# A change to a kernel

A Trainium2 kernel in Tile. Each change is traced through the code before it is run; then its result is given, and at the end why.

## The inputs

From the reference program:

~~~python
D_MODEL = 1024
BATCH = 1
SEQ = 256
DEPTH = 2
CHUNK = 64
QBLOCK = 64
N_EVEN = (DEPTH + 1) // 2
N_ODD = DEPTH // 2
A_HEADS = 8
A_HEAD_DIM = 64
A_WIDTH = A_HEADS * A_HEAD_DIM
IDX_HEADS = 16
IDX_DIM = 64
TOPK_MAX = 256
REL_BUCKETS = 32
REL_MAX_DIST = 128
B_GROUPS = 8
B_GROUP_DIM = 64
B_WIDTH = B_GROUPS * B_GROUP_DIM
B_CHUNK = 128
C_HEADS = 8
C_KEY_DIM = 128
C_VAL_DIM = 128
C_WIDTH = C_HEADS * C_VAL_DIM
D_FF = 2816
CONV_WIDTH = 3
EPS = 1e-6
AB_SPLITS = (A_WIDTH, A_WIDTH, A_WIDTH, IDX_HEADS * IDX_DIM, IDX_DIM, IDX_HEADS, B_WIDTH, B_WIDTH)
AB_IN = sum(AB_SPLITS)
C_SPLITS = (C_HEADS * C_KEY_DIM, C_HEADS * C_KEY_DIM, C_WIDTH, C_WIDTH)
C_IN = sum(C_SPLITS)
F32 = jnp.float32
DEPTH_2 = 1
DELTA_HEAD_DIM = 128
DELTA_WIDTH = D_MODEL // 2
N_DELTA_HEADS = DELTA_WIDTH // DELTA_HEAD_DIM
SHORT_CONV = 5
POOL_WINDOWS = (2, 4, 8, 16)
N_POOL_GROUPS = len(POOL_WINDOWS)
POOL_WIDTH = D_MODEL - DELTA_WIDTH
POOL_GROUP_DIM = POOL_WIDTH // N_POOL_GROUPS
def setup_inputs(seed=0):
    out = dict(first_inputs(seed))
    for name, value in second_inputs(seed + 1).items():
        if name != "x":
            out[name + "_2"] = value
    return out
def setup_inputs(seed=0):
    import zlib
    import numpy as np
    out = dict(_drawn_inputs(seed))
    spreads = {}
    factors = {'ab_b_s': 4.099,
     'norm_mix_w_2': 3.061,
     'head_norm_w_2': 6.738,
     'pool_scale_2': 3.982,
     'norm_ffn_w_2': 4.169,
     'norm_final_w_2': 2.833}
    for name, (base, spread) in spreads.items():
        noise = np.random.default_rng([zlib.crc32(name.encode()), seed]).standard_normal(out[name].shape)
        drawn = base * np.exp(spread * noise) if base else spread * noise
        out[name] = __import__('jax').numpy.asarray(drawn.astype(out[name].dtype))
    for name, factor in factors.items():
        out[name] = (out[name] * factor).astype(out[name].dtype)
    return out
~~~

## The kernel

This version passes the check below. Parts that the changes do not touch are left out, as marked.

~~~python
from contextlib import ExitStack
import numpy as np
import concourse.bass as bass
import concourse.tile as tile
from concourse import mybir
F32 = mybir.dt.float32
F32R = mybir.dt.float32r
U8 = mybir.dt.uint8
AF = mybir.ActivationFunctionType
OP = mybir.AluOpType
AX = mybir.AxisListType
PSUM = bass.MemoryType.PSUM
# ... lines 13 to 51 left out
class Kernel:
    def __init__(self, ctx, tc, I, out, dbg=None, stop=99):
        self.tc, self.nc, self.I, self.out, self.dbg, self.stop = tc, tc.nc, I, out, dbg, stop
# ... lines 55 to 73 left out
    def load(self, tile_ap, src):
        self.nc.sync.dma_start(tile_ap, src)
    def param(self, tile_ap, src):
        self.nc.gpsimd.dma_start(tile_ap, src)
    def row_bc(self, src_row, n, parts=128):
        return bass.AP(tensor=src_row.tensor, offset=src_row.offset, ap=[[0, parts], [1, n]])
    def gains(self, more=1):
        I = self.I
# ... lines 82 to 84 left out
        while len(self.gain_rows) < min(self.gain_at + 1 + more, len(rows)):
# ... lines 86 to 90 left out
    def blk(self, w2, k0, nk, c0, ncol):
        return {"src": w2[k0 * 128:(k0 + nk) * 128, c0:c0 + ncol].rearrange("(k p) c -> p k c", p=128), "nk": nk, "nc": ncol}
    def plan(self):
        I, u = self.I, []
# ... lines 95 to 99 left out
        def rows(w2, c0, order=(0, 2, 4, 6)):
            for k0 in order[::2]:
                b = self.blk(w2, k0, 4, c0, 512)
# ... lines 103 to 144 left out
    def prepare(self):
        b, k0, k1, c0, c1 = self.units[self.pos + len(self.ready)]
# ... lines 147 to 149 left out
        v = b["v"][:, k0:k1, c0:c1]
        h = self.spl.tile([128, 1024], F32R, name="wh")
        l = self.spl.tile([128, 1024], F32R, name="wl")
        hv = h.rearrange("p (k c) -> p k c", k=k1 - k0)
        lv = l.rearrange("p (k c) -> p k c", k=k1 - k0)
        nc.scalar.copy(hv, v)
# ... lines 156 to 162 left out
    def fetch(self, b):
        t = self.rawp.tile([128, 2048], F32, name="w")
        b["v"] = t[:, : b["nk"] * b["nc"]].rearrange("p (k c) -> p k c", k=b["nk"])
        self.load(b["v"], b["src"])
    def take(self, nk, ncol, final=False):
        while len(self.ready) <= (0 if final else self.ahead) and self.pos + len(self.ready) < len(self.units):
# ... lines 169 to 173 left out
    def split_x(self, h, l, src):
        self.nc.scalar.copy(h, src)
        self.nc.vector.tensor_tensor(l, src, h.bitcast(F32), op=OP.subtract)
# ... lines 177 to 197 left out
    def formA(self, ps, x, k0, first, last, final=False):
        wh, wl = self.take(2, 512, final)
        xh, xl = x
        for u, t in ((0, 0), (1, 0), (0, 1), (1, 1)) if final else ((0, 0), (0, 1), (1, 0), (1, 1)):
                k = k0 + u
# ... lines 203 to 277 left out
    def normT(self, g, i=0, between=()):
# ... lines 279 to 284 left out
        for t, q in self.norm(g, xn, i):
# ... lines 286 to 293 left out
            self.nc.scalar.copy(a, pv)
            late.append((a, b, pv))
        while late:
# ... lines 297 to 299 left out
    def out_steps(self, y, segs):
        ps, seen, out = {}, {}, []
        def step(c, k0, i, last):
            if c not in ps:
                ps[c] = [self.acc(), self.acc()]
            self.formA(ps[c], y[k0], i, c not in seen, last, last and len(ps) == 2 and c == segs[-1][0])
# ... lines 306 to 309 left out
        for n, (c, k0) in enumerate(segs):
            final = all(a != c for a, _ in segs[n + 1:])
            for i in (0, 2):
                out.append(lambda c=c, k0=k0, i=i, last=final and i == 2: step(c, k0, i, last))
        return out
    @staticmethod
    def weave(main, side, rest=0):
        n, m, done = len(main), len(side), 0
        for i, f in enumerate(main):
            f()
            want = min(m, m * (i + 1) // (n - rest))
            while done < want:
# ... lines 322 to 341 left out
        nc, I, per = self.nc, self.I, self.per
# ... lines 343 to 352 left out
    def params(self, pool):
        nc, I, per = self.nc, self.I, self.per
# ... lines 355 to 378 left out
        def conv(l):
            p = self.transposes([stage[:, 4 * l + i, :] for i in range(4)])
            nc.scalar.copy(self.cw[l], four(p)[:, :, :44])
# ... lines 382 to 394 left out
        nc, I = self.nc, self.I
# ... lines 396 to 419 left out
    def mixer_ab(self):
        nc, I, sm = self.nc, self.I, self.sm
        with ExitStack() as st:
            sp = st.enter_context(self.tc.tile_pool(name="s1", bufs=1))
# ... lines 424 to 452 left out
            nc.scalar.copy(bs, bt[:8, :384])
# ... lines 454 to 459 left out
            nc.scalar.copy(kiw, p[:80, :S])
# ... lines 461 to 479 left out
            def index_keys_turned():
                p = self.transposes([dup[:, t].rearrange("p d c -> p (d c)") for t in range(2)])
                nc.scalar.copy(ikT, p[:, :S])
            def bias_part(i):
                p = self.tp()
                nc.tensor.matmul(p, self.flip, brev[:, 2 * i:2 * i + 2, :], start=True, stop=True)
                nc.scalar.copy(bias[:, 2 * i:2 * i + 2, :], p.rearrange("p (a c) -> p a c", a=2))
            def spatial(i):
                if i < 2:
                    p = self.transposes([ws[:, 4 * i + j, :] for j in range(4)])
                    nc.scalar.copy(wsT[:, 4 * i:4 * i + 4, :], p.rearrange("p (a c) -> p a c", a=4))
# ... lines 491 to 580 left out
            def turn(t, q):
                if q == 0:
                    pT[t] = b8()
                for kt in range(t + 1):
                    p = self.transposes([pr[t][:, 4 * q + j, kt * 128:(kt + 1) * 128] for j in range(4)])
                    nc.scalar.copy(pT[t].rearrange("p h (k c) -> p k h c", k=2)[:, kt, 4 * q:4 * q + 4, :],
# ... lines 587 to 596 left out
            def v_done(ps):
                for t in range(2):
                    nc.scalar.copy(vt[:, t, :], ps[t])
# ... lines 600 to 637 left out
            held = []
            main = pairs(qT, 0.125) + pairs(kT) + self.formA_steps(x, v_done)
            main += self.formA_steps(x, held.append) + self.formA_steps(x, held.append)
            self.along(main, {
# ... lines 642 to 645 left out
                11: ((expo, 1, range(4, 8)), (turns[0],), (share, 1, 0)), 12: ((turn, 1, 0), (share, 1, 1)),
                13: ((turn, 1, 1), (expo, 0, range(8))), 14: ((share, 0, 0), (share, 0, 1), (turns[1],)),
                15: ((turn, 0, 0), (turns[2],)), 16: ((turn, 0, 1), (values, 1)), 17: ((values, 0), (turns[3],))})
            gv_done(held[0])
            gu_done(held[1])
# ... lines 651 to 657 left out
        nc, I, sm = self.nc, self.I, self.sm
# ... lines 659 to 716 left out
    def mixer_c(self):
        nc, I, sm = self.nc, self.I, self.sm
        with ExitStack() as st:
            sp = st.enter_context(self.tc.tile_pool(name="s3", bufs=1))
# ... lines 721 to 723 left out
            at = sp.tile([128, 8, 2, 128], F32, name="at")
# ... lines 725 to 727 left out
            for t in range(2):
                for c in range(2):
                    nc.scalar.copy(self.half(t, c), self.sums[c][t])
# ... lines 731 to 756 left out
            def i_done(c):
                def f(ps):
                    for t in range(2):
                        nc.scalar.copy(iv[:, t, c * 512:(c + 1) * 512], ps[t])
                return f
            def gate_done(c):
                def f(ps):
                    for t in range(2):
                        gts = gt[:, t, c * 512:(c + 1) * 512]
                        nc.scalar.activation(gts, ps[t], AF.Tanh, scale=0.5)
                        nc.vector.scalar_tensor_tensor(gts, gts, 1.0, ps[t], op0=OP.add, op1=OP.mult)
# ... lines 768 to 827 left out
            def tiles(hp):
# ... lines 829 to 832 left out
                nc.scalar.copy(ax[:, 2 * hp:2 * hp + 2, :], two(p[:, :256]))
# ... lines 834 to 898 left out
    def mixer_d(self):
        nc, I, sm = self.nc, self.I, self.sm
        with ExitStack() as st:
            sp = st.enter_context(self.tc.tile_pool(name="s5", bufs=1))
# ... lines 903 to 939 left out
            def to_tokens(src, dst, t):
                p = self.transposes([src[:, h, t * 128:(t + 1) * 128] for h in range(4)])
                nc.scalar.copy(dst[:, t], four(p))
# ... lines 943 to 949 left out
            def rates(i):
                if i == 0:
                    p = self.mm()
                    self.formB(p[:, :S], x)
                    nc.scalar.copy(abT, p[:16, :S])
# ... lines 955 to 991 left out
            def keys(i):
# ... lines 993 to 1002 left out
                else:
                    t = i - 3
                    p = self.transposes([kt[:, t, h, :] for h in range(4)])
                    nc.scalar.copy(kT[0][:, :, t * 128:(t + 1) * 128], four(p))
# ... lines 1007 to 1046 left out
            def turned(n):
                g = groups[n]
                p = self.transposes([T[g][:, h, :] for h in range(4)])
                nc.scalar.copy(U[g], four(p))
# ... lines 1051 to 1057 left out
            def level(n):
                li, g = 1 + n // 4, groups[n % 4]
                d, t = g
                def first():
                    W1[g] = wk.tile([128, 4, 128], F32, name="W1", bufs=3)
                    nc.scalar.copy(W1[g], four(product(Cn[g], U[g])))
# ... lines 1064 to 1066 left out
                def third():
                    if li < 6:
                        p = self.transposes([U[g][:, h, :] for h in range(4)])
                        nc.scalar.copy(T[g], four(p))
# ... lines 1071 to 1105 left out
            def pool_load(gi):
# ... lines 1107 to 1111 left out
                nc.scalar.copy(buf[:, 16:272], p[:, :S])
                pool[gi] = buf
            def pool_sum(gi):
                buf = pool[gi]
                cur, first, step, i = buf[:, :280], 0, 1, 1
                while step < 2 << gi:
# ... lines 1118 to 1144 left out
            def start(d):
# ... lines 1146 to 1148 left out
                nc.scalar.copy(vn[g], p)
# ... lines 1150 to 1152 left out
            def state(d):
                p = into(self.tp() if d else self.mm(), kd[d, d], vn[d, d])
                st1[d] = t4(wk, "st1")
                (nc.scalar.copy if d else nc.vector.tensor_copy)(st1[d], p)
            def fresh(d):
# ... lines 1158 to 1164 left out
                nc.scalar.copy(vn[o], four(p))
# ... lines 1166 to 1168 left out
                for h in range(4):
                    hc = slice(h * 128, (h + 1) * 128)
                    nc.tensor.matmul(p[:, hc], DT[0, t][:, h, :], vn[0, t][:, h, :], start=True, stop=False)
                    nc.tensor.matmul(p[:, hc], DT[1, t][:, h, :], vn[1, t][:, h, :], start=False, stop=False)
                    nc.tensor.matmul(p[:, hc], qdec[d][:, h, :], st1[d][:, h, :], start=False, stop=True)
                sso = sm.tile([128, 4], F32, name="sso4")
                ov[t] = wk.tile([128, 512], F32, name="ov")
                for h in range(4):
                    nc.scalar.activation(four(ov[t])[:, h, :], four(p)[:, h, :], AF.Square, scale=sc[:, 4 * t + h:4 * t + h + 1],
                                         accum_out=sso[:, h:h + 1])
                r = self.rstd(sso, 1.0 / 128, 4)
                nc.gpsimd.tensor_scalar(r, r, 0.5, None, op0=OP.mult)
                nc.gpsimd.tensor_tensor(r, r, sc[:, 4 * t:4 * t + 4], op=OP.mult)
                for h in range(4):
                    nc.vector.scalar_tensor_tensor(ov[t][:, h * 128:(h + 1) * 128], four(p)[:, h, :], r[:, h:h + 1], ghd,
                                                   op0=OP.mult, op1=OP.mult)
                nc.vector.tensor_tensor(ov[t], ov[t], gz[0][:, t, :], op=OP.mult)
            y = []
            def outputs_turned(t):
                if t == 0:
                    y.extend(self.spl.tile([128, D], F32R, name="xn", bufs=2).rearrange("p (k c) -> p k c", k=4) for _ in range(2))
                p = self.transposes([ov[t][:, h * 128:(h + 1) * 128] for h in range(4)])
                cs = slice(t * 128, (t + 1) * 128)
                self.split_x(y[0][:, :, cs], y[1][:, :, cs], four(p))
            gz = []
            def z_done(ps):
                gz.append(sp.tile([128, 2, 512], F32, name="kT"))
                for t in range(2):
                    nc.scalar.activation(gz[0][:, t, :], ps[t], AF.Tanh, scale=0.5)
                    nc.vector.scalar_tensor_tensor(gz[0][:, t, :], gz[0][:, t, :], 1.0, ps[t], op0=OP.add, op1=OP.mult)
            call = lambda f, *a: lambda: f(*a)
            rates(0)
            self.weave(qkv(4, kT), [call(rates, i) for i in (1, 2, 3)])
            vs, qs = qkv(8, vT), qkv(0, qT)
            column = lambda n: vs[n]()
            for step in (((pool_load, 0), (keys, 0), (keys, 1), (rates, 4)),
                         ((pool_sum, 0), (pool_load, 1), (keys, 2), (decays, 0)),
                         ((pool_mean, 0), (exps, 0), (pool_load, 2), (keys, 3), (keys, 4), (pool_sum, 1), (decays, 1)),
                         ((pool_mean, 1), (exps, 1), (products, 0), (pool_out, 0), (pool_load, 3), (decays, 2), (pool_sum, 2)),
                         ((pool_low, 0), (exps, 2), (pool_mean, 2), (matrix, 0), (pool_out, 1), (column, 0), (decays, 3),
                          (pool_sum, 3)),
                         ((pool_low, 1), (exps, 3), (pool_mean, 3), (matrix, 1), (products, 1), (pool_out, 2), (turned, 0),
                          (column, 1)),
                         ((pool_low, 2), (matrix, 2), (pool_out, 3), (turned, 1), (column, 2)),
                         ((pool_low, 3), (matrix, 3), (turned, 2), (column, 3)),
                         ((column, 4), (turned, 3))):
                for f, n in step:
                    f(n)
            lv = self.pipeline([lambda n=n: level(n) for n in range(24)], (0, 1, 3))
            dense = [lambda: [to_tokens(vT[0], vt, t) for t in range(2)]]
            for n in range(5):
                dense.append(qs[n])
                if n < 4:
                    dense.append(call(late_decays, n))
            self.weave(lv[:24], dense + [call(queries, i) for i in (2, 3, 0, 1)])
            for f in lv[24:]:
                f()
            out = self.out_steps({0: y, 4: yP}, ((0, 4), (1, 4), (0, 0), (1, 0)))
            def experts():
                self.x_stack.close()
                for b, *_ in self.units:
                    if "v" not in b:
                        self.fetch(b)
                raw2 = self.ctx.enter_context(self.tc.tile_pool(name="raw2", bufs=self.RAW2, side="right"))
                self.expert_plan()
                self.slots += [self.rawp] * 2 + [raw2] * self.RAW2
                self.expert_ahead(len(self.slots))
            self.along(self.formA_steps(x, z_done) + out, {
                0: ((start, 0),), 1: ((start, 1),), 2: ((state, 0), (state, 1)), 3: ((fresh, 0), (fresh, 1), (experts,)),
                4: ((outputs, 0),), 5: ((outputs, 1),), 6: ((outputs_turned, 0),), 7: ((outputs_turned, 1),)})
        self.rate_h = None
        self.dump("h6", self.h.rearrange("p a b -> p (a b)"))
    def expert_plan(self):
        wg, wu, wd = [self.I[f"expert_w_{n}_2"][0] for n in ("gate", "up", "down")]
        src = []
        for e in range(NE):
            for w in (wg, wu):
                src += [w[e, k * 128:(k + 1) * 128, :] for k in range(8)]
            v = wd[e].rearrange("(cb j p) c -> j p cb c", cb=4, j=4)
            if e < NE - 1:
# ... lines 1249 to 1259 stand in the diff
            self.blocks.append(v)
# ... lines 1261 to 1267 stand in the diff
        with ExitStack() as st:
            sp = st.enter_context(self.tc.tile_pool(name="s6", bufs=1))
            wk = st.enter_context(self.tc.tile_pool(name="s6w", bufs=2))
            pr = sp.tile([128, 2, NE], F32, name="pr")
            oh = sp.tile([128, 2, NE, CAP], F32, name="oh")
            xgT = sp.tile([128, 8, 512], F32, name="xgT")
            raw3 = st.enter_context(self.tc.tile_pool(name="raw3", bufs=self.RAW3))
            slots += [self.rawp] * 3 + [raw3] * self.RAW3
# ... lines 1276 to 1283 stand in the diff
                for k in range(k0, k0 + 4):
                    nc.tensor.matmul(logits[t][:, :NE], xnT[:, k, t * 128:(t + 1) * 128], rw[:, k, :], start=k == 0,
                                     stop=k == 7)
            def softmax(t):
                p = logits[t][:, :NE]
                nmx = sm.tile([128, 1], F32, name="nmx1")
                nc.vector.tensor_reduce(nmx, p, axis=AX.X, op=OP.max, negate=True)
                den = sm.tile([128, 1], F32, name="den1")
                nc.scalar.activation(pr[:, t, :], p, AF.Exp, bias=nmx, accum_out=den)
                nc.vector.reciprocal(den, den)
                nc.vector.tensor_scalar(pr[:, t, :], pr[:, t, :], den, None, op0=OP.mult)
            for t, q in self.norm(g, [xn[:, t, :] for t in range(2)]):
                if t and q:
                    router(0, 0)
                p = self.transposes([xn[:, t, (4 * q + j) * 128:(4 * q + j + 1) * 128] for j in range(4)])
                nc.scalar.copy(xnT[:, 4 * q:4 * q + 4, t * 128:(t + 1) * 128], p.rearrange("p (j c) -> p j c", j=4))
            router(0, 4)
# ... lines 1301 to 1308 stand in the diff
            wkt, cnt = both[:NE, 0], both[:NE, 1]
            nc.vector.tensor_copy(wkt, p[:NE, :S])
            for _ in range(CAP // 8):
                m8 = sm.tile([NE, 8], F32, name="m8e")
                nc.vector.max(m8, wkt)
                nc.vector.match_replace(wkt, m8, wkt, GONE)
            nc.vector.tensor_scalar(wkt, wkt, GONE, None, op0=OP.is_equal)
            nc.vector.tensor_tensor_scan(cnt, wkt, wkt, 0.0, OP.add, OP.max)
            nc.vector.tensor_tensor(cnt, cnt, wkt, op=OP.mult)
            p = self.transposes([cnt[:, :128], cnt[:, 128:]])
            slot = sm.tile([128, 2, NE], F32, name="slot", bufs=1)
            nc.vector.tensor_copy(slot, p.rearrange("p (t c) -> p t c", t=4)[:, :2, :NE])
            def chosen(e0, e1):
                for t in range(2):
                    n = e1 - e0
                    nc.vector.tensor_tensor(oh[:, t, e0:e1], iot.to_broadcast([128, n, CAP]),
                                            slot[:, t, e0:e1, None].to_broadcast([128, n, CAP]), op=OP.is_equal)
            def gather(k, e0, e1, p):
                for t in range(2):
                    nc.tensor.matmul(p, xn[:, t, k * 128:(k + 1) * 128], oh[:, t, e0:e1].rearrange("p e c -> p (e c)"),
# ... lines 1329 to 1338 stand in the diff
                (nc.scalar.copy if k % 2 else nc.vector.tensor_copy)(xgT[:, k, 128:], p[:, :384])
# ... lines 1340 to 1346 stand in the diff
                    nc.vector.tensor_scalar(rp[:, t], oh[:, t, e:e + 1, :].to_broadcast([128, 4, CAP]), pr[:, t, e:e + 1],
                                            None, op0=OP.mult)
                p = self.transposes([rp[:, t].rearrange("p r c -> p (r c)") for t in range(2)])
                sct = wk.tile([128, 2, 128], F32, name="sct")
                nc.scalar.copy(sct, p[:, :S].rearrange("p (t c) -> p t c", t=2))
                return sct
            acc = []
            def expert(e):
                x = lambda k: xgT[:, k, e * CAP:(e + 1) * CAP]
                pg = []
                hg = wk.tile([128, 512], F32, name="hg", bufs=1)
                for i in range(2):
                    p = self.mm()
                    def project(v, k):
                        for cb in range(4):
                            nc.tensor.matmul(p[32 * cb:32 * cb + 32, :], x(k), v[:, cb * 512:(cb + 1) * 512], start=k == 0,
                                             stop=k == 7)
# ... lines 1364 to 1372 stand in the diff
                            acc.extend([self.acc(), self.acc()] for _ in range(2))
                    if i == 0:
                        nc.scalar.activation(hg, p, AF.Silu)
                    else:
                        nc.vector.tensor_tensor(hg, hg, p, op=OP.mult)
                p = self.transposes([hg[:, j * 128:(j + 1) * 128] for j in range(4)])
                hT = wk.tile([128, 4, 128], F32, name="hT", bufs=1)
                nc.scalar.copy(hT, p.rearrange("p (j c) -> p j c", j=4))
                py = [self.mm(), self.tp()]
                def down(v, j, i, c):
                    h = hT[:, j, i * 32:(i + 1) * 32]
                    nc.tensor.matmul(py[c][32 * i:32 * i + 32, :], h, v, start=j == 0, stop=j == 3)
                def back(c):
                    yv = wk.tile([128, 512], F32, name="yv")
                    (nc.scalar.copy if c else nc.vector.tensor_copy)(yv, py[c])
                    for t in range(2):
                        nc.tensor.matmul(acc[t][c], sct[:, t, :], yv, start=e == 0, stop=e == NE - 1)
                if e < NE - 1:
                    for j in range(4):
                        for i in range(2):
                            block(lambda v: [down(v[:, u, c * 512:(c + 1) * 512], j, 2 * i + u, c)
                                             for c in range(2) for u in range(2)])
                    for c in range(2):
                        back(c)
                else:
                    for c in range(2):
                        for j in range(4):
                            block(lambda v: [down(v[:, i, :], j, i, c) for i in range(4)])
                        back(c)
                        for t in range(2):
                            self.add_h(t, c, acc[t][c])
            for e in range(NE):
                expert(e)
            self.dump("h7", self.h.rearrange("p a b -> p (a b)"))
            fin = [xgT[:, 2 * t:2 * t + 2, :].rearrange("p a b -> p (a b)") for t in range(2)]
            gfin = self.gains()
            for t, q in self.norm(gfin, fin):
                if q == 1:
                    self.load(self.out[0, t * 128:(t + 1) * 128, :], fin[t])
    RAW2, RAW3 = 6, 6
    def run(self):
        self.ctx.enter_context(self.tc.manual_schedule())
        self.ahead = 3
        self.low = self.nc.vector
        self.plan()
        self.setup()
        with ExitStack() as st:
            self.spl = st.enter_context(self.tc.tile_pool(name="spl", bufs=4))
            self.x_stack = st.enter_context(ExitStack())
            self.xtp = self.x_stack.enter_context(self.tc.tile_pool(name="xtp", bufs=1, side="right"))
            self.mixer_ab()
            if self.stop <= 1:
                return
            self.late = st.enter_context(self.tc.tile_pool(name="late", bufs=1))
            self.ffn(0)
            if self.stop <= 2:
                return
            self.mixer_c()
            if self.stop <= 3:
                return
            self.ffn(1)
            if self.stop <= 4:
                return
            self.mixer_d()
            if self.stop <= 5:
                return
        self.moe()
_NAMES = (
    "x", "rel_bias", "hgrn_lb", "mix_norm", "ffn_norm", "final_norm", "ab_w_in", "ab_idx_k_norm", "ab_gmlp_norm",
    "ab_w_s", "ab_b_s", "ab_w_out", "c_w_in", "c_out_norm", "c_w_out", "ffn_w_up", "ffn_conv_w", "ffn_conv_b",
    "ffn_w_down", "norm_mix_w_2", "w_in_2", "conv_w_2", "a_log_fwd_2", "dt_bias_fwd_2", "a_log_bwd_2",
    "dt_bias_bwd_2", "head_norm_w_2", "pool_w_2", "pool_scale_2", "w_out_2", "norm_ffn_w_2", "router_w_2",
    "expert_w_gate_2", "expert_w_up_2", "expert_w_down_2", "norm_final_w_2",
)
def kernel(**inputs):
    import concourse.bacc as bacc
    from concourse.bass_utils import run_bass_kernel_spmd
    nc = bacc.Bacc("TRN2", target_bir_lowering=False, num_devices=1)
    named = {n: np.ascontiguousarray(np.asarray(inputs[n])) for n in _NAMES}
    named.update(constants())
# ... lines 1453 to 1462 left out
~~~

## The check

Each version is built for the chip and then run in the instruction-level simulator with its race detector on. The run must end, and the outputs must be finite and agree with the reference within bounds. A version can fail by a data race, a semaphore race, a deadlock, NaN or inf, wrong values, a read of memory that it has not written, or a refusal by the build. The simulator fills memory that was never written with NaN and refuses most reads of bytes that still belong to an earlier tile. Tile gives a tile its slot at its first write; tiles of one tag take their slots in the order in which the code first writes them, while other ready work may be reordered; a deadlock over slots is found when the kernel is built.

## Change 1, to the kernel above

~~~diff
--- before.py
+++ after.py
@@ -1249,11 +1249,13 @@
                 src += [v[j, :, 2 * i:2 * i + 2, :] for j in range(4) for i in range(2)]
             else:
                 src += [v[j, :, :, c * 512:(c + 1) * 512] for c in range(2) for j in range(4)]
-        self.src, self.slots, self.blocks, self.used, self.held = src, [], [], 0, 0
+        self.src, self.slots, self.blocks, self.used = src, [], [], 0
     def expert_ahead(self, n):
-        while len(self.blocks) < min(n - self.held, len(self.src)):
+        while len(self.blocks) < min(n, len(self.src)):
             src = self.src[len(self.blocks)]
-            v = self.slots[len(self.blocks) % len(self.slots)].tile([128, 2048], F32, name="w")
+            i = len(self.blocks)
+            n1 = len(self.slots) - 1
+            v = self.slots[i if i < n1 else (i - n1) % (n1 + 1)].tile([128, 2048], F32, name="w")
             if len(src.shape) == 3:
                 v = v.rearrange("p (a c) -> p a c", a=src.shape[1])
             self.load(v, src)
@@ -1261,7 +1263,7 @@
     def expert_block(self, use):
         use(self.blocks[self.used])
         self.used += 1
-        self.expert_ahead(self.used + len(self.slots))
+        self.expert_ahead(self.used + len(self.slots) - (self.used < 11))
     def moe(self):
         nc, I, sm = self.nc, self.I, self.sm
         slots, ahead, block = self.slots, self.expert_ahead, self.expert_block
@@ -1276,8 +1278,7 @@
             g = self.gains()
             xnT = raw3.tile([128, 2048], F32, name="w").rearrange("p (k c) -> p k c", k=8)
             xn = raw3.tile([128, 2048], F32, name="w").rearrange("p (t c) -> p t c", t=2)
-            self.held = 2
-            ahead(len(slots))
+            ahead(len(slots) - 2)
             rw, iot = self.rw, self.crow[:, None, 64 + S:]
             logits = [self.mm(), self.mm()]
             def router(t, k0):
@@ -1301,8 +1302,7 @@
             router(1, 0)
             softmax(0)
             router(1, 4)
-            self.held = 1
-            ahead(len(slots))
+            ahead(len(slots) - 1)
             softmax(1)
             p = self.transposes([pr[:, 0, :], pr[:, 1, :]])
             both = wk.tile([128, 2, S], F32, name="yv")
@@ -1329,10 +1329,9 @@
                                      start=t == 0, stop=t == 1)
             def gather_first(k0):
                 p = self.acc()
-                for i in range(4):
+                for i in range(2):
                     gather(k0 + i, 0, 4, p[:, i * 128:(i + 1) * 128])
-                for c, f in ((0, nc.vector.tensor_copy), (2, nc.scalar.copy)):
-                    f(xgT[:, k0 + c:k0 + c + 2, :128], p.rearrange("p (k c) -> p k c", k=4)[:, c:c + 2, :])
+                nc.scalar.copy(xgT[:, k0:k0 + 2, :128], p[:, :256].rearrange("p (k c) -> p k c", k=2))
             def gather_rest(k):
                 p = self.acc()
                 gather(k, 4, NE, p[:, :384])
@@ -1340,7 +1339,7 @@
             chosen(0, 4)
             gather_first(0)
             chosen(4, NE)
-            gather_first(4)
+            gather_first(2)
             def scatter_rows(e):
                 rp = wk.tile([128, 2, 4, CAP], F32, name="rp")
                 for t in range(2):
@@ -1364,9 +1363,9 @@
                     for k in range(8):
                         block(lambda v: project(v, k))
                         if e == 0 and i == 0:
+                            if k % 2 and k < 5:
+                                gather_first(k + 3)
                             gather_rest(k)
-                            if k == 7:
-                                self.held = 0
                     if i == 0:
                         sct = scatter_rows(e)
                         if e == 0:
~~~

### Trace

1. The hunks, in order.
- `expert_plan`: `self.held` is dropped.
- `expert_ahead`: the bound becomes `min(n, len(self.src))`; the pool of block `i` becomes `slots[i if i < n1 else (i - n1) % (n1 + 1)]` with `n1 = len(self.slots) - 1`. This touches tag `w` in `rawp`, `raw2`, `raw3`.
- `expert_block`: the look-ahead is `used + len(slots) - (used < 11)`.
- `moe`: the two early calls become `ahead(len(slots) - 2)` and `ahead(len(slots) - 1)`.
- `gather_first`: two k-chunks per call instead of four, PSUM `p[:, :256]`, one ScalarE copy into `xgT[:, k0:k0 + 2, :128]`.
- Second early call: `gather_first(2)` instead of `gather_first(4)`.
- Expert loop: `gather_first(k + 3)` at odd `k < 5`; the reset of `held` goes.

2. Coverage of `xgT[:, :, :128]`. Is any chunk read by `project` before it is gathered? The calls are `gather_first(0)` for chunks 0 and 1, `gather_first(2)` for 2 and 3, then k=1 gives `gather_first(4)` for 4 and 5, and k=3 gives `gather_first(6)` for 6 and 7. k=5 fails `k < 5`. `x(k)` for e=0 reads `xgT[:, k, 0:32]`: chunk 4 is read at k=4 and written at k=1; chunk 6 is read at k=6 and written at k=3. `CAP` is 32, since `gather(k, 0, 4, ...)` fills 128 columns. All eight chunks are written ahead of their readers.

3. The PSUM side of `gather_first`. Chunk i=0 runs its `start=t == 0` and `stop=t == 1` pair into columns 0:128 before i=1 starts in 128:256. The Trainium skill, page "PSUM — Partial Sum Buffer", states that a starting matmul clears written-bits over the bank and leaves the data, so the finished first group survives. The copy reads `p[:, :256]` as `[128, 2, 128]`, only written columns, matching the destination; ScalarE may read PSUM. Each new `self.acc()` tile is released by its own copy, and the long-lived `acc.extend(...)` comes only after the k loop of i=0. The body of `acc()` is left out.

4. The slot list. `experts` appends `[self.rawp] * 2 + [raw2] * self.RAW2`, giving indices 0–1 `rawp` and 2–7 `raw2`. `moe` appends `[self.rawp] * 3 + [raw3] * self.RAW3`, giving 8–10 `rawp` and 11–16 `raw3`, length 17. The `bufs` of `rawp` is left out; its five entries in the list suggest 5. `raw3` has 6 slots, and `xnT` and `xn` are `raw3.tile(..., name="w")`, so they hold two of the six.

5. The old mapping as a yardstick. `i % 17` with look-ahead 17 gives block `used + 16` the list position of block `used - 1`, just consumed. `held` trimmed the look-ahead while `xnT` or `xn` lived: 15 blocks with both alive (blocks 11–14 in four free `raw3` slots), 16 with `xn` alive, and 17 after k=7.

6. The call in `experts`. Length 8, `n1 = 7`, n=8. Blocks 0–6 take indices 0–6. Block 7 gives `(7 - 7) % 8 = 0`, so `rawp`, not `raw2`. After this call `rawp` holds blocks 0, 1, 7 and `raw2` holds blocks 2–6, five of its six. In the old code block 7 sat in `raw2`.

7. The calls in `moe`. Length 17, `n1 = 16`. `ahead(15)` issues blocks 8–14: 8, 9, 10 go to `rawp`, 11–14 to `raw3`. `rawp` now has six expert tiles, 0, 1, 7, 8, 9, 10, against five list entries. With five slots, block 10 needs block 0 released, and block 0 is consumed only by `project` at e=0, k=0, which follows the norm, router, top-k and gathers. Those steps do not depend on the weight loads: `xn` and `xnT` are created before `ahead(15)` and written by compute engines, and `rw` and `crow` come from `params`. The loads go through `nc.sync`, and behind block 10 on that queue stand only later blocks and the final output stores. Whether `self.gains()` loads on the same queue is left out, but that call precedes `ahead(15)`.

8. First-write order in `raw3`. Is a cycle formed through it? Tiles of one tag are first written in the order the code writes them. In the code, the loads of blocks 11–14 into `raw3` tag `w` come from `ahead(len(slots) - 2)`, placed before `for t, q in self.norm(g, [xn[:, t, :] ...])`, which first writes `xn`, and before the copy into `xnT`. So `xn` is first written after blocks 11–14. Those loads follow block 10's load on the sync queue, under `manual_schedule`. Block 10 waits for block 0's release. Block 0's release needs `project(v, 0)`, which reads `xgT`, which comes from `gather`, which reads `xn`. The chain closes: `xn` after block 14, block 14 behind block 10, block 10 after block 0's reader, and that reader after `xn`. This corrects step 7: the norm does depend on the loads, through the tag order. In the old code, `rawp` held exactly 0, 1, 8, 9, 10, and none of the fifteen loads waited on an expert matmul.

9. The weak links of step 8. The cycle needs `rawp` to have five slots, inferred from the list alone. It also needs blocks 11–14 to stay behind block 10. If the scheduler issues them past the blocked block 10, `xn` gets its slot, block 0 is consumed, and block 10 follows. The line that gives `rawp` its `bufs` is not printed.

10. Steady state, if that point is passed. `ahead(16)` puts block 15 in `raw3`: `xnT`, `xn` and 11–14 fill six, and block 15 takes the slot of `xnT`, whose last reader `router(1, 4)` precedes it. With used=1 the bound is 17, and block 16 gets index 0, `rawp`. Live `rawp` tiles are then 1, 7, 8, 9, 10, 16, again six; block 16 waits on block 1, the next consumed. Used=2 issues block 17 (`rawp`, waits on block 7), while blocks up to 10 are already loaded. Blocks 18–23 go to `raw2`, with room. At used=8, 9, 10 blocks 23, 24, 25 issue; used=11 gives bound 28, blocks 26 and 27. Block 27 has index 11, `raw3`, while 12–15 live and `xn` is done: room. From block 16 the period is 17 with look-ahead 17, as before. No wait points at a later consumer here.

11. Data order. `self.blocks` still follows `self.src` index by index, so each `use` gets the right weights whatever the pool; values are unaffected.

12. Weighing. The gather changes close in steps 2 and 3. The new fault is block 7 landing in `rawp` because `n1` is 7 during `experts`, which oversubscribes that pool before any expert block is consumed. With the tag order in `raw3`, this gives the cycle of step 8, which would be found at build. The forecast is a deadlock over slots, with a pass as the alternative should `rawp` be larger or the loads be reordered.

Verdict before the run: it deadlocks (chance of passing: 36 in 100).

### Result

The version deadlocked.

~~~text
DeadlockException: Deadlock detected!
Tile w_9059 (needed by I-9060, InstDMACopy from kernel.py::75) is waiting for a slot of tag 'w' (without tag= or offset=, a tile's tag is its name) of pool 'raw' (bufs=5); all of that tag's slots are held by w_8805, w_8807, w_8819, w_9055, w_9057.
If the tiles on a line above must be live at the same time, raise bufs= for their tag or give some of them another tag.
  line 1457, in kernel: with tile.TileContext(nc) as tc:
~~~

## Trying a fix

Steps 6 to 8 found it. `w_8819` is block 7, which `n1 = 7` sends to `raw`; `w_8805`, `w_8807`, `w_9055`, `w_9057` are blocks 0, 1, 8, 9, and `w_9059` is block 10. `n1` must be 16 already in `experts`, leaving block 7 to `raw2`.

~~~diff
--- before.py
+++ after.py
@@ -1255,5 +1255,5 @@
             src = self.src[len(self.blocks)]
             i = len(self.blocks)
-            n1 = len(self.slots) - 1
+            n1 = self.RAW2 + self.RAW3 + 4
             v = self.slots[i if i < n1 else (i - n1) % (n1 + 1)].tile([128, 2048], F32, name="w")
             if len(src.shape) == 3:
~~~

With `n1` at 16 in both calls, `rawp` first holds blocks 0, 1, 8, 9, 10, exactly its five slots, and block 16 follows block 0. In `raw3`, blocks 11–14, `xn` and `xnT` fill six slots; block 15 follows `xnT`, and block 27 comes after the last gather. From `used` 11 on, each new block has a freed slot. The remaining risk is the unprinted `acc()` and the regrouped gathers, which appear sound. Chance of passing: 90 in 100.

The patched version passed the check.

The run confirms that with `n1` at 16 the build ends and the check passes, gather hunks included; it was not run on a chip. The patch cures the fault for the check and gives up nothing of the change. "`n1` must be 16 already in `experts`" is too strong: any value above 7 keeps block 7 in `raw2` at that call, and 16 is the value that the change's own formula gives in `moe`. No other printed line has the slip.

## Why change 1 failed

The rule comes from the message: tiles of one tag that must be live together need as many slots, and six cannot be live in five. A wait for a slot is harmless only where the release does not depend on the waiting load. The closing link, `xn` written after blocks 11 to 14 behind block 10, is likely rather than shown, since the message names the waiting tile and the five tiles that hold the slots, but not what keeps those five from being released.

Before the change, `len(self.blocks) % len(self.slots)` gave block 7 index 7 while the list had eight entries, so its growth to 17 moved no block already placed.

On a chip. The build stops while the instructions are being ordered, so no program exists and nothing reaches a chip.

The trace in hindsight. Steps 6 and 7 decided it, and step 8 gave the likely closing link. Step 7's "Those steps do not depend on the weight loads" is false, since `xn` is first written after blocks 11 to 14 in the same tag; step 8 corrected it. Step 4 guessed five slots from the list; the message confirms `bufs=5`. Step 9's doubt is settled: no reordering escaped the wait. Step 10 ran past the failure, and its six live `rawp` tiles at used=1 included block 7, which the patched version leaves in `raw2`. Its "12–15 live" at used=11 is a miscount: blocks 0 to 10 are consumed by then, so 11–15 are live and block 27 takes the sixth `raw3` slot. Its "look-ahead 17" holds from used=11; before that the look-ahead is 16. The gather hunks of steps 2 and 3 passed together with the rest, not alone.

To carry over. When a prefetch ring picks a pool by an index built from the length of a list that grows between calls, evaluate the index at each call with the length it has then. Count the tiles loaded per pool and tag before the first consumer runs against that tag's `bufs`.
